# Differential attention, two gated feed-forward layers and a delta-rule mixer, normalised

A Trainium2 kernel in Tile, and a series of changes to it. Each change is traced through the code, then its result is given.

The kernel carries 512 tokens of width 1024, as four blocks of 128 rows, through an attention layer, a feed-forward layer, a mixer, a second feed-forward layer and a final norm. Weights arrive in `raw` tiles and are split into `whi` and `wlo` parts of type float32r, and `mm3` multiplies the parts in three matmuls. The weight pool `wp` has three `raw` slots and four slots each for `whi` and `wlo`; most activations share the 61 slots of tag `w`, and PSUM has eight one-bank tiles. TensorE instructions keep their program order through `manual_schedule`, and a task heap in Python decides where deferred work enters that order. Tile places the other engines' instructions and derives the semaphores from tile accesses; `pin` and `issue_after` add order in chosen places.

## The inputs

The reference program's inputs, by name, type and shape:

~~~text
x: float32 [1, 512, 1024]
l0_norm_g: float32 [1024]
l0_w_in: float32 [1024, 8192]
l0_q_norm_g: float32 [64]
l0_k_norm_g: float32 [64]
l0_lam_q1: float32 [64]
l0_lam_k1: float32 [64]
l0_lam_q2: float32 [64]
l0_lam_k2: float32 [64]
l0_head_norm_g: float32 [128]
l0_w_out: float32 [2048, 1024]
l1_norm_g: float32 [1024]
l1_w_in: float32 [1024, 4096]
l1_lam_re: float32 [128, 64]
l1_lam_im: float32 [128, 64]
l1_log_dt: float32 [128]
l1_b_re: float32 [128, 64, 16]
l1_b_im: float32 [128, 64, 16]
l1_c_re: float32 [128, 16, 64]
l1_c_im: float32 [128, 16, 64]
l1_d: float32 [2048]
l1_w_glu: float32 [2048, 2048]
l1_b_glu: float32 [2048]
l1_w_out: float32 [2048, 1024]
c_2: float32 [1, 1024]
ada_w_2: float32 [1, 1024, 9216]
ada_b_2: float32 [1, 9216]
norm_g_2: float32 [1, 3, 1024]
ffn1_w_in_2: float32 [1, 1024, 5632]
ffn1_w_out_2: float32 [1, 2816, 1024]
ffn2_w_in_2: float32 [1, 1024, 5632]
ffn2_w_out_2: float32 [1, 2816, 1024]
mix_w_in_2: float32 [1, 1024, 6672]
conv_w_2: float32 [1, 4, 3072]
a_log_2: float32 [1, 8]
dt_bias_2: float32 [1, 8]
dn_norm_g_2: float32 [1, 128]
pool_w_2: float32 [1, 4, 128, 128]
pool_scale_2: float32 [1, 512]
pool_proj_2: float32 [1, 512, 1024]
dn_proj_2: float32 [1, 1024, 1024]
mix_w_out_2: float32 [1, 1024, 1024]
final_g_2: float32 [1024]
~~~

## The kernel

This version passes the check below. Parts that the changes do not touch are left out, as marked.

~~~python
import math
import heapq
from contextlib import ExitStack
import concourse.bass as bass
import concourse.tile as tile
from concourse import mybir
from concourse._compat import with_exitstack
F32 = mybir.dt.float32
F32R = mybir.dt.float32r
AF = mybir.ActivationFunctionType
ALU = mybir.AluOpType
AX = mybir.AxisListType
P = 128
S = 512
NT = S // P
D = 1024
KD = D // P
EPS = 1e-6
NEG = -3.0e38
DA_HEADS = 16
BRANCH = 2048
LAM0 = 0.8 - 0.6
SLOPES = [2.0 ** (-8.0 * (i + 1) / DA_HEADS) for i in range(DA_HEADS)]
FFN = 2816
KF = FFN // P
SLOTS = 61
PRIO = 200
DL = dict(ada=21.24, qk=11.18, p0=10.0, wt=6.0, o=14.0, U=10.0, hn=7.73, lev=3.5, ch=2.2, cs=25.33, po=13.74, pr=18.0, T=3.17, la=6, gs=4, gp=5, Ts=6.12, P2=150)
ORDER = ["M1", "M4", "M7", "M6", "M5", "M2", "M3"]
TOTAL = [80, 77, 80, 43]
EXTRA = [4, 0, 0, 0, 0, 1, 0, 1]
class Net:
    def __init__(self, ctx, tc, a):
        self.tc, self.nc, self.a = tc, tc.nc, a
        nc = self.nc
        pool = lambda name, bufs=1, **k: ctx.enter_context(tc.tile_pool(name=name, bufs=bufs, **k))
        self.const = pool("const")
        self.hp = pool("hp")
        self.wp = pool("wp", 4)
        self.wk = pool("wk", SLOTS)
        self.sp = pool("sp", 4)
        self.dram = pool("dram", 1, space=bass.MemoryType.DRAM)
        self.ps = pool("ps", 1, space=bass.MemoryType.PSUM)
        self.now, self.seq, self.tasks = 0.0, 0, []
        self.by_dma = True
        self.mod, self.ada_queue, self.ada_busy, self.scratch = {}, [], False, None
        self.ident = self.const.tile([P, P], F32, name="ident")
        self.mhalf = self.const.tile([P, 8], F32, name="mhalf")
        nc.vector.memset(self.mhalf, -0.5)
        self.x = [None] * NT
    def later(self, delay, fn):
        heapq.heappush(self.tasks, (self.now + delay, self.seq, fn))
        self.seq += 1
    def spend(self, us):
        self.now += us
        while self.tasks and self.tasks[0][0] <= self.now:
            heapq.heappop(self.tasks)[2]()
    def run_until(self, cond):
        while not cond():
            due, _, fn = heapq.heappop(self.tasks)
            self.now = max(self.now, due)
            fn()
    def mm(self, out, a, b, start=True, stop=True, onto=False):
        self.nc.tensor.matmul(out, a, b, start=start, stop=stop, skip_group_check=onto)
        n = math.prod(b.shape[1:])
        self.now += 0.00167 * n if b.dtype == F32 else max(0.107, 0.00042 * n)
    def mm3(self, out, a, b, first, last, onto=False):
        self.mm(out, a[0], b[0], first, False, onto)
        self.mm(out, a[0], b[1], False, False, onto)
        self.mm(out, a[1], b[0], False, last, onto)
    def transpose4(self, out, src):
        for j in range(4):
            self.nc.tensor.transpose(out[:, j * P:(j + 1) * P], src(j), self.ident)
            self.now += 0.11
    def bank(self, name):
        return self.ps.tile([P, 512], F32, tag="b", name=name, bufs=8)
    def tile(self, name, dt=F32):
        return self.wk.tile([P, 512], dt, tag="w", name=name)
    def split(self, hi, lo, src):
        return (self.nc.scalar.copy(hi, src),
                self.nc.vector.tensor_tensor(lo, src, hi.bitcast(F32), op=ALU.subtract))
    def raw_w(self, src, kk, nn):
        raw = self.wp.tile([P, kk, nn], F32, tag="raw", name="raw", bufs=3)
        self.nc.sync.dma_start(raw, src.rearrange("(k p) n -> p k n", p=P))
        return raw
    def load_w(self, src, kk, nn):
        raw = self.raw_w(src, kk, nn)
        if not self.by_dma:
            return self.split_w(raw)
        hi = self.wp.tile([P, kk, nn], F32R, tag="whi", name="whi")
        lo = self.wp.tile([P, kk, nn], F32R, tag="wlo", name="wlo")
        self.nc.scalar.copy(hi, raw)
        self.nc.scalar.mul(lo, hi.bitcast(F32), -1.0)
        self.nc.gpsimd.dma_start(lo, src.rearrange("(k p) n -> p k n", p=P), accum_op=ALU.add)
        return hi, lo
    def split_w(self, raw):
        _, kk, nn = raw.shape
        hi = self.wp.tile([P, kk, nn], F32R, tag="whi", name="whi")
        lo = self.wp.tile([P, kk, nn], F32R, tag="wlo", name="wlo")
        self.split(hi, lo, raw)
        return hi, lo
    def bcast(self, dst, row, eng=None):
        (eng or self.nc.gpsimd).dma_start(dst, row.unsqueeze(0).broadcast_to([P, row.shape[0]]))
    def load_x(self, t):
        self.x[t] = [self.tile("x") for _ in range(2)]
        for i in range(2):
            self.nc.sync.dma_start(self.x[t][i], self.a["x"][0, t * P:(t + 1) * P, i * 512:i * 512 + 512])
    def pin(self, *ins):
        for i in ins:
            self.tc.keep_in_program_order(i)
    def gemm_tok(self, act, kt, w, evict, tail=0, before=None):
        banks = {}
        ng = kt // 2
        def part(g, wt, t):
            if t not in banks:
                banks[t] = self.bank("acc")
            for j in range(2):
# ... lines 118 to 122 left out
        load = lambda g: self.load_w(w[g * 256:(g + 1) * 256, :], 2, 512)
        if ng <= 4 and not tail:
            wts = [load(g) for g in range(ng)]
            for t0 in (0, 2):
# ... lines 127 to 153 left out
    def gemm_col(self, w, kt, mov, evict):
        hi, lo = self.load_w(w, kt, P)
        b = self.bank("acc")
        for k in range(kt):
            self.mm3(b, (hi[:, k, :], lo[:, k, :]), mov(k), k == 0, k == kt - 1)
            self.spend(0)
        evict(b)
# ... lines 161 to 171 left out
    MOVING = dict(M1="B11", M2="B21", M3="B22", M4="T4", M5="T1", M6="T2", M7="T3")
    PLACE = dict(M1=(0, 0), M2=(0, 0), M6=(1, 0), M7=(1, 1), M4=(2, 0), M5=(2, 1), M3=(2, 1))
    def quarter(self, src):
        if self.half is None:
            self.half = [self.wp.tile([P, 8, P], F32R, tag=n, name=n) for n in ("whi", "wlo")]
# ... lines 177 to 182 left out
    def fast_load(self, w):
        nc = self.nc
        raw = [self.wp.tile([P, 4, 256], F32, tag="raw", name="raw", bufs=3) for _ in range(2)]
# ... lines 186 to 188 left out
        S1, S2, S3, S4 = (self.tile(f"S{i + 1}").rearrange("p (k n) -> p k n", k=4) for i in range(4))
# ... lines 190 to 195 left out
    def fast_feat(self, jobs, near=None):
# ... lines 197 to 201 left out
        def load(i):
            st.append(dict(w=self.fast_load(jobs[i][0]), banks={}, n=set()))
        def mul(i, m):
            d, need = st[i], self.MOVING[m]
            b, half = self.PLACE[m]
            if b not in d["banks"]:
                d["banks"][b] = self.bank("acc")
            out = d["banks"][b][:, 256 * half:256 * half + 256]
            self.run_until(lambda: self.parts.get(need, 0) >= 2)
            hi, lo = self.quarter(d["w"][m])
            onto = m in ("M2", "M3")
            for k in range(4):
                self.mm3(out, (hi[:, k, :], lo[:, k, :]), self.quads[need](k), k == 0 and not onto, k == 3, onto)
                self.spend(0)
        def ends(i, m):
            d, bk = st[i], st[i]["banks"]
            add = lambda o, x, y: nc.vector.tensor_tensor(o, x, y, op=ALU.add)
            if m == "M1":
                d["u"], d["d0"], d["d1"] = self.tile("u"), self.tile("d0"), self.tile("d1")
# ... lines 221 to 241 left out
    def hact(self, k, t):
        return tuple(h[:, k, t * P:(t + 1) * P] for h in self.hT)
    def hmov(self, k):
        return self.hT[0][:, k, :], self.hT[1][:, k, :]
    def rstd(self, ssq, n, count, pin=lambda i: None):
        nc = self.nc
        ms = self.sp.tile([P, 8], F32, tag="ms", name="ms")
        pin(nc.vector.tensor_scalar(ms[:, :n], ssq, 1.0 / count, EPS, op0=ALU.mult, op1=ALU.add))
        r = self.sp.tile([P, 8], F32, tag="rs", name="rs")
        pin(nc.gpsimd.tensor_tensor(r[:, :n], ms[:, :n], self.mhalf[:, :n], op=ALU.pow))
        return r[:, :n]
    def norm_start(self, gain, shift, quads=False):
        self.scratch = None
        self.hT = [self.hp.tile([P, KD, S], F32R, tag=f"hT{i}", name=f"hT{i}") for i in range(2)]
        self.gain, self.shift, self.ready = gain, shift, 0
        if not quads:
            return self.norm_tile
        self.parts, self.rows_, self.quads, self.extra, self.late = {}, {}, {}, {}, []
        self.inside = dict(B11=(0, 0), B21=(4, 0), B12=(0, 256), B22=(4, 256), T1=(0, 256))
        for q, (k0, c) in self.inside.items():
            self.quads[q] = lambda k, k0=k0, c=c: tuple(h[:, k0 + k, c:c + 256] for h in self.hT)
        for q in ("T3", "T2", "T4"):
            x = [[self.tile(q, F32R).rearrange("p (k n) -> p k n", k=2) for _ in range(2)] for _ in range(2)]
            self.extra[q] = x
            self.quads[q] = lambda k, x=x: tuple(h[k // 2][:, k % 2, :] for h in x)
        return self.quad_tile
    def norm_reset(self):
        self.ssq = [self.sp.tile([P, 2], F32, tag="ssq", name="ssq") for _ in range(NT)]
    def norm_half(self, t, half):
        self.nc.scalar.activation(self.tile("tmp"), self.x[t][half], AF.Square,
                                  accum_out=self.ssq[t][:, half:half + 1])
    def norm_rstd(self, t):
        s = self.ssq[t]
        self.nc.vector.tensor_tensor(s[:, 0:1], s[:, 0:1], s[:, 1:2], op=ALU.add)
        return self.rstd(s[:, 0:1], 1, D)
    def norm_rows(self, t, r, half):
        nc = self.nc
        h = self.tile("hn")
        nc.vector.scalar_tensor_tensor(h, self.x[t][half], r, self.gain[half], op0=ALU.mult, op1=ALU.mult)
        if self.shift is not None:
            (nc.gpsimd if half else nc.vector).tensor_tensor(h, h, self.shift[half], op=ALU.add)
        return h
# ... lines 284 to 297 left out
    def quad_tile(self, t):
# ... lines 299 to 320 left out
        else:
            p0, p1 = self.rows_[t - 2]
            T = {q: self.tile(q) for q in ("T1", "T2", "T3", "T4")}
            def sums():
                sub = lambda o, x, y, e=nc.vector: e.tensor_tensor(T[o], x, y, op=ALU.subtract)
                sub("T3", h1, h0, nc.gpsimd)
                sub("T1", h0, p0)
                sub("T2", h1, T["T1"])
                sub("T4", p1, T["T2"])
# ... lines 330 to 334 left out
    def gated_add(self, gate, squares, then=None):
        nc = self.nc
        def evict(half, t, bank):
            if half and then:
                with self.tc.high_priority(offset=PRIO):
                    finish(half, t, bank)
                    then(t)
            else:
                finish(half, t, bank)
        def finish(half, t, bank):
            if gate is None:
                nc.vector.tensor_tensor(self.x[t][half], bank, self.x[t][half], op=ALU.add)
            else:
                tmp = self.tile("tmp")
# ... lines 349 to 353 left out
    def ada_init(self):
        nc = self.nc
        self.silu_c = self.const.tile([P, KD], F32, name="silu_c")
        e = self.sp.tile([P, KD], F32, tag="ms", name="ec")
        nc.scalar.activation(e, self.cols[:, 3:11], AF.Exp, scale=-1.0)
        nc.vector.tensor_scalar(e, e, 1.0, None, op0=ALU.add)
        nc.vector.reciprocal(e, e)
        nc.vector.tensor_tensor(self.silu_c, self.cols[:, 3:11], e, op=ALU.mult)
        self.ones = self.const.tile([P, P], F32R, name="ones")
        nc.vector.tensor_scalar(self.ones, self.ident, 0.0, 1.0, op0=ALU.mult, op1=ALU.add)
    def ada(self, s, kind, step, scratch=False):
        nc, a = self.nc, self.a
        dst = self.mod[s, kind] = [None, None]
        if scratch:
            if self.scratch is None:
                self.scratch = [self.hp.tile([P, KD, S], dt, tag=f"hT{i}", name=f"ada{i}") for i, dt in ((0, F32), (1, F32R))]
                self.turn = {}
            sc = self.scratch
        def tile_(name, dt=F32, places=None):
            if not scratch:
                return self.tile(name, dt)
            n = self.turn[name] = self.turn.get(name, -1) + 1
            return sc[0 if dt == F32 else 1][:, places[n % len(places)], :]
        def one(k, half, acc):
            c0 = s * 3 * D + kind * D + half * 512
            raw = tile_("araw", places=(0, 1, 6, 7))
            (nc.gpsimd if scratch else nc.sync).dma_start(raw, a["ada_w_2"][0, k * P:(k + 1) * P, c0:c0 + 512])
            if k == 0:
                acc = tile_("aacc", places=(2, 3))
                nc.vector.tensor_scalar(acc, raw, self.silu_c[:, 0:1], None, op0=ALU.mult)
            else:
                nc.vector.scalar_tensor_tensor(acc, raw, self.silu_c[:, k:k + 1], acc, op0=ALU.mult, op1=ALU.add)
            if k < KD - 1:
                self.later(step, lambda: one(k + 1, half, acc))
                return
            ab = self.tile("ab")
            self.bcast(ab, a["ada_b_2"][0, c0:c0 + 512])
            gb = None
            if kind == 1:
                gb = tile_("gb", places=(4, 5))
                self.bcast(gb, a["norm_g_2"][0, s, half * 512:half * 512 + 512])
            hi, lo = tile_("ahi", F32R, (0, 1)), tile_("alo", F32R, (2, 3))
            self.split(hi, lo, acc)
            self.later(DL["ada"], lambda: go(half, hi, lo, ab, gb))
            if half == 0:
                self.later(step, lambda: one(0, 1, None))
            else:
                self.ada_busy = False
                self.later(step, self.ada_next)
        def go(half, hi, lo, ab, gb):
            b = self.bank("sc")
            self.mm(b, self.ones, hi, True, False)
            self.mm(b, self.ones, lo, False, True)
            nc.vector.tensor_tensor(ab, b, ab, op=ALU.add)
            if kind == 1:
                nc.vector.scalar_tensor_tensor(ab, ab, 1.0, gb, op0=ALU.add, op1=ALU.mult)
            if kind == 2 and s != 1:
                nc.vector.tensor_scalar(ab, ab, 0.5, None, op0=ALU.mult)
            dst[half] = ab
        self.ada_queue.append(lambda: one(0, 0, None))
        self.ada_next()
    def ada_next(self):
        if self.ada_queue and not self.ada_busy:
            self.ada_busy = True
            self.ada_queue.pop(0)()
    def ada_wait(self, *need):
        self.run_until(lambda: all(self.mod[n][1] is not None for n in need))
    def start(self, w):
        nc, pin = self.nc, self.pin
        row = [self.tile("grow") for _ in range(2)]
        one = self.tile("one")
        self.cols, self.rows = (self.const.tile([P, n], F32, name=name) for name, n in (("cols", 192), ("rows", 272)))
        pin(nc.vector.memset(one[:, :P], 1.0))
        for i in range(2):
            pin(nc.gpsimd.memset(row[i], 0.0))
        raws = [[self.tile("raw") for _ in range(2)] for _ in range(NT)]
        def load(g):
            for j in range(2):
                nc.sync.dma_start(raws[g][j], w[(2 * g + j) * P:(2 * g + j + 1) * P, 0:512])
        for i in range(2):
            nc.sync.dma_start(row[i][0:1, :], self.a["l0_norm_g"][i * 512:i * 512 + 512].unsqueeze(0))
        for t in range(NT):
            self.load_x(t)
            if t == 0:
                nc.sync.dma_start(self.ident, self.a["k_ident"])
            if t == 2:
                nc.sync.dma_start(self.cols, self.a["p_cols"])
                self.bcast(self.rows, self.a["p_rows"][0], nc.sync)
            load(t)
        self.norm_reset()
        self.norm_start(None, None)
        gain = [self.bank("sc") for _ in range(2)]
        for i in range(2):
            self.mm(gain[i], one[:, :P], row[i])
        wts, banks, rows = [], {}, {}
        def squares(t):
            for half in range(2):
                pin(nc.scalar.activation(self.tile("tmp"), self.x[t][half], AF.Square,
                                         accum_out=self.ssq[t][:, half:half + 1]))
        def normed(t):
            s = self.ssq[t]
            pin(nc.vector.tensor_tensor(s[:, 0:1], s[:, 0:1], s[:, 1:2], op=ALU.add))
            r = self.rstd(s[:, 0:1], 1, D, pin)
            rows[t] = [self.tile("hn") for _ in range(2)]
            for half in range(2):
                pin(nc.vector.scalar_tensor_tensor(rows[t][half], self.x[t][half], r, gain[half], op0=ALU.mult, op1=ALU.mult))
        def weights(g):
            hi = self.wp.tile([P, 2, 512], F32R, tag="whi", name="whi")
            lo = self.wp.tile([P, 2, 512], F32R, tag="wlo", name="wlo")
            for j in range(2):
                self.anchor_act = nc.scalar.copy(hi[:, j, :], raws[g][j])
                pin(self.anchor_act)
            wts.append((hi, lo))
        def lows(g):
            for j in range(2):
                hi, lo = (x[:, j, :] for x in wts[g])
                self.anchor = nc.vector.tensor_tensor(lo, raws[g][j], hi.bitcast(F32), op=ALU.subtract)
                pin(self.anchor)
        def turned(t):
            for half in range(2):
                b = self.bank("sc")
                self.transpose4(b, lambda j: rows[t][half][:, j * P:(j + 1) * P])
                ks, ts_ = slice(4 * half, 4 * half + 4), slice(t * P, (t + 1) * P)
                pin(*self.split(self.hT[0][:, ks, ts_], self.hT[1][:, ks, ts_], b.rearrange("p (k n) -> p k n", k=4)))
            self.ready += 1
        def product(t, g):
            if t not in banks:
                banks[t] = self.bank("acc")
            for j in range(2):
                k = 2 * g + j
                self.mm3(banks[t], self.hact(k, t), (wts[g][0][:, j, :], wts[g][1][:, j, :]), k == 0, k == KD - 1)
# ... lines 485 to 514 left out
        for g in range(4):
            product(3, g)
        self.first = banks
    def params(self, gq, gk, hg, lam, nlam):
        nc = self.nc
        ls = self.const.tile([P, 2], F32, name="ls")
        nc.vector.scalar_tensor_tensor(gq, gq, -0.125, gk, op0=ALU.mult, op1=ALU.mult)
        nc.vector.tensor_scalar(hg, hg, 1.0 - LAM0, None, op0=ALU.mult)
        for i in range(2):
            nc.vector.tensor_tensor_reduce(lam[2 * i], lam[2 * i], lam[2 * i + 1], scale=1.0, scalar=0.0,
                                           op0=ALU.mult, op1=ALU.add, accum_out=ls[:, i:i + 1])
        nc.scalar.activation(ls, ls, AF.Exp)
        nc.vector.tensor_tensor(nlam, ls[:, 1:2], ls[:, 0:1], op=ALU.subtract)
        nc.vector.tensor_scalar(nlam, nlam, -LAM0, None, op0=ALU.add)
        self.ada_init()
    def attention_layer(self):
        nc, a, sp = self.nc, self.a, self.sp
        small = lambda name, n=1: self.const.tile([P, n], F32, name=name)
        w = a["l0_w_in"]
        self.start(w)
        d3 = self.tile("d3")
        nc.gpsimd.dma_start(d3, a["k_d3"])
        cols, rows = self.cols, self.rows
        gq, gk, hg = (cols[:, i:i + 1] for i in range(3))
        lam = [rows[:, 64 * i:64 * i + 64] for i in range(4)]
        after = self.tc.issue_after
        with after(self.anchor.ins), after(self.anchor_act.ins):
            self.params(gq, gk, hg, lam, nlam := small("nlam"))
        q_, k_, v_, z_, o_, og_, av_ = {}, {}, {}, {}, {}, {}, {}
        done = dict(attn=-1, og=0)
        def qk(g, which):
            lo_, hi_ = slice(0, 64), slice(64, P)
            own, other = (lo_, hi_), (hi_, lo_)
            tiles = lambda name: [[self.tile(name, F32R) for _ in range(4)] for _ in range(2)]
            dst = tiles("qkT")
            if which == 0:
                los = [self.tile("qkl", F32R) for _ in range(4)]
                q_[g] = dst
            else:
                los = tiles("qkl")
                k_[g] = dst, los
            raws = {}
            def across(out, src):
                nc.sync.dma_start(out.bitcast(F32), src.bitcast(F32))
            def evict(t, bank):
                raw = self.tile("qraw")
                nc.scalar.copy(raw, bank)
                sq = self.tile("sq")
                nc.scalar.activation(sq, raw, AF.Square)
                ss = sp.tile([P, 8], F32, tag="ss8", name="ss8")
                nc.vector.tensor_reduce(ss, sq.rearrange("p (h d) -> p h d", d=64), axis=AX.X, op=ALU.add)
                r = self.rstd(ss, 8, 64)
                r3 = raw.rearrange("p (h d) -> p h d", d=64)
                nc.gpsimd.tensor_tensor(r3, r3, r.unsqueeze(2).broadcast_to([P, 8, 64]), op=ALU.mult)
                if which == 0:
                    self.later(DL["qk"] + 1.5 * t, lambda: query(t, raw))
                    return
                raws[t] = raw
                if t == NT - 1:
                    for h in range(4):
                        self.later(DL["qk"] + 1.5 * h, lambda h=h: key(h))
            def query(t, raw):
                b = self.bank("tr")
                self.transpose4(b, lambda h: raw[:, h * P:(h + 1) * P])
                for m in range(2):
                    o = own[m]
                    nc.scalar.activation(dst[m][t][o], b[o], AF.Copy, scale=gq[o])
                for m in range(2):
                    o = own[m]
                    nc.vector.scalar_tensor_tensor(los[t][o], b[o], gq[o], dst[m][t][o].bitcast(F32), op0=ALU.mult,
                                                   op1=ALU.subtract)
                    across(dst[m][t][other[m]], los[t][o])
            def key(h):
                b = self.bank("tr")
                self.transpose4(b, lambda t: raws[t][:, h * P:(h + 1) * P])
                for m in range(2):
                    o = own[m]
                    nc.scalar.copy(dst[m][h][o], b[o])
                    across(dst[m][h][other[m]], dst[m][h][o])
                for m in range(2):
                    o = own[m]
                    nc.vector.tensor_tensor(los[m][h][o], b[o], dst[m][h][o].bitcast(F32), op=ALU.subtract)
                    across(los[m][h][other[m]], los[m][h][o])
            c0 = which * BRANCH + g * 512
            if g == which == 0:
                for t in range(NT):
                    evict(t, self.first[t])
                return
            self.gemm_tok(self.hact, KD, w[:, c0:c0 + 512], evict)
        def vg(g):
            v_[g] = [self.tile("v") for _ in range(NT)]
            self.gemm_tok(self.hact, KD, w[:, 2 * BRANCH + g * 512:2 * BRANCH + g * 512 + 512],
                          lambda t, bank: nc.scalar.copy(v_[g][t], bank))
        def zg(g):
            z = [self.tile("z") for _ in range(4)]
            for i in range(2):
                c0 = 3 * BRANCH + g * 512 + i * 256
                self.gemm_feat(w[:, c0:c0 + 256], lambda n, bank: nc.scalar.copy(z[2 * i + n], bank))
            for t in z:
                nc.scalar.activation(t, t, AF.Silu)
            z_[g] = z
            for i in range(4):
                if 4 * g + i in o_:
                    self.later(2.0 + 1.5 * i, lambda h=4 * g + i: og(h))
        def attn(g, total):
            step = [total / 4 * f for f in (0.13, 0.20, 0.29, 0.38)]
            def head(h):
                bias = self.tile("bias")
                nc.scalar.mul(bias, d3, -SLOPES[h])
                st = sp.tile([P, 2, NT], F32, tag="st", name="st")
                rs = sp.tile([P, 2, NT], F32, tag="rsum", name="rsum")
                unit(h, 0, bias, st, rs)
            def unit(h, b, bias, st, rs):
                L = P * (b + 1)
                qs, (kh, kl) = q_[g], k_[g]
                hs = slice(h % 4 * P, h % 4 * P + P)
                W = max(L, 256)
                mn = sp.tile([P, 2], F32, tag="mx", name="mn")
                p_ = []
                for m in range(2):
# ... lines 635 to 637 left out
                    pt = self.tile(f"p{m}")
# ... lines 639 to 645 left out
                co = sp.tile([P, 1], F32, tag="co", name="co")
# ... lines 647 to 653 left out
            def trans(h, b, p0, rs):
# ... lines 655 to 658 left out
                wt = self.tile("wt")
                nc.scalar.copy(wt[:, :P * (b + 1)], tr[:, :P * (b + 1)])
                self.later(DL["wt"], lambda: weigh(h, b, wt, rs))
            def weigh(h, b, wt, rs):
# ... lines 663 to 669 left out
                o = self.tile("o")
                o3 = o.rearrange("p (b n) -> p b n", b=NT)
                bc = lambda r: r.unsqueeze(2).broadcast_to([P, NT, P])
                nc.vector.tensor_tensor(o3, av.rearrange("p (b n) -> p b n", b=NT), bc(rs[:, 0, :]), op=ALU.mult)
                sq = self.tile("sq")
                nc.scalar.activation(sq, o, AF.Square)
                ss = sp.tile([P, NT], F32, tag="ss4", name="ss4")
                nc.vector.tensor_reduce(ss, sq.rearrange("p (b n) -> p b n", b=NT), axis=AX.X, op=ALU.add)
                r = self.rstd(ss, NT, P)
                nc.gpsimd.tensor_tensor(o3, o3, bc(r), op=ALU.mult)
                o_[h] = o
                if g in z_:
# ... lines 682 to 685 left out
        def og(h):
            tr = self.bank("tr")
            self.transpose4(tr, lambda b: o_[h][:, b * P:(b + 1) * P])
            f = self.tile("ogf")
            nc.vector.scalar_tensor_tensor(f, tr, hg, z_[h // 4][h % 4], op0=ALU.mult, op1=ALU.mult)
            og_[h] = (self.tile("oghi", F32R), self.tile("oglo", F32R))
            self.split(*og_[h], f)
# ... lines 693 to 703 left out
        def attn_done(g):
            self.run_until(lambda: done["attn"] >= g)
        qk(0, 0)
        qk(0, 1)
        vg(0)
        attn(0, TOTAL[0])
        zg(0)
        self.ada(0, 0, 6)
# ... lines 712 to 723 left out
        for t in range(NT):
            self.load_x(t)
        wo(0)
        qk(3, 0)
# ... lines 728 to 737 left out
    def ffn(self, s, win, wout, nxt):
        nc = self.nc
        sg, gT, gs = {}, {}, {}
        def gate(i):
            def done(bank, d0, d1):
                for o, d in ((d0[:, :256], bank), (d1, d1), (d0[:, 256:], d0[:, 256:])):
                    nc.scalar.activation(o, d, AF.Silu)
                sg[i] = d0, d1
            return done
        def up(i):
            def done(bank, *d):
                c = slice(0, 256), slice(256, 512)
                nc.vector.tensor_tensor(d[0][:, c[0]], bank, sg[i][0][:, c[0]], op=ALU.mult)
                nc.gpsimd.tensor_tensor(d[1], d[1], sg[i][1], op=ALU.mult)
                nc.gpsimd.tensor_tensor(d[0][:, c[1]], d[0][:, c[1]], sg[i][0][:, c[1]], op=ALU.mult)
                for n in range(2):
                    gT[2 * i + n] = d[n]
            return done
        self.by_dma = False
        if s == 2:
            self.ada(2, 2, 3.0)
        wts = [self.load_w(win[g * 512:(g + 1) * 512, c0:c0 + 256], 4, 256) for c0 in (0, FFN) for g in range(2)]
        sta = lambda n: lambda k: tuple(x[:, k % 4, n % 2 * P:n % 2 * P + P] for x in wts[n // 2 * 2 + k // 4])
        first = [self.tile("d0") for _ in range(2)]
        sg[0] = first
        def ev_up(n, bank):
            gT[n] = sg[0][n]
            nc.vector.tensor_tensor(gT[n], bank, gT[n], op=ALU.mult)
# ... lines 766 to 768 left out
        def split_g(k):
            if k not in gs:
                gs[k] = self.tile("gs", F32R), self.tile("gs", F32R)
                self.split(*gs[k], gT[k])
        def act(k, t):
            split_g(k)
            return tuple(g[:, t * P:(t + 1) * P] for g in gs[k])
# ... lines 776 to 778 left out
        if s == 0:
            self.ada(1, 0, 2.5, True)
            self.ada(1, 1, 2.5, True)
        self.ada_wait((s, 2))
        self.norm_reset()
        for half in range(2):
            ev = self.gated_add(self.mod[s, 2], True, self.lazily(nxt) if half else None)
            self.gemm_tok(act, KF, wout[:, half * 512:half * 512 + 512], lambda t, b: ev(half, t, b), 4 if half else 0)
    def lazily(self, make):
        fn = []
        def call(t):
            if not fn:
                fn.append(make())
            fn[0](t)
        return call
    def next_norm(self, s):
        self.ada_wait((s, 0), (s, 1))
        return self.norm_start(self.mod[s, 1], self.mod[s, 0], s != 1)
    def mixer(self):
        nc, a, sp = self.nc, self.a, self.sp
        H = 8
        win = a["mix_w_in_2"][0]
        C = self.const
# ... lines 802 to 804 left out
        small = lambda name, n=NT: sp.tile([P, n], F32, tag=f"sm{n}", name=name, bufs=24 if n == NT else 4)
        cst = self.tile("cst")
# ... lines 807 to 813 left out
        Q_ = [self.tile(f"Q{i}") for i in range(3)]
        for q in Q_:
            nc.gpsimd.memset(q, 0.0)
        G = lambda name: C.tile([P, H, NT], F32, name=name)
        beta, gc, egc = G("beta"), G("gc"), G("egc")
        gdram = self.dram.tile([H, S], F32, name="gdram")
        fl = lambda x: x.rearrange("p h t -> p (h t)")
        st = {"gates": False, "qkv": -1, "delta": -1, "og": 0}
        def ev_ba(bank):
            ba = self.tile("ba")
            nc.scalar.copy(ba[:16], bank[:16, :])
            self.later(1.5, lambda: ba_trans(ba))
        def ba_trans(ba):
# ... lines 827 to 831 left out
            work = self.tile("gwork")
# ... lines 833 to 855 left out
            def cumsum():
                cs = self.bank("sc")
                self.mm(cs[:, :32], tri, fl(y))
                nc.vector.tensor_copy(fl(gc), cs[:, :32])
                nc.scalar.activation(egc, gc, AF.Exp)
                self.later(1.0, rows)
            def rows():
                tr2 = self.bank("sc")
                nc.tensor.transpose(tr2[:32, :P], fl(gc), self.ident)
                gt = self.tile("gt")
                nc.vector.tensor_copy(gt[:32, :P], tr2[:32, :P])
                nc.gpsimd.dma_start(gdram.rearrange("h (t n) -> (h t) n", n=P), gt[:32, :P])
                st["gates"] = True
            self.later(DL["cs"], cumsum)
        conv_out = {}
        def ev_conv(n):
            def ev(bank):
                r = self.tile("cvr")
                nc.scalar.copy(r, bank)
                y = self.tile("cvy")
# ... lines 876 to 882 left out
        def conv(n):
            self.gemm_col(win[:, 512 + n * P:512 + (n + 1) * P], KD, self.hmov, ev_conv(n))
        def mm4(out, a_, b_, t0=0, cols=lambda x: x):
            for t in range(t0, NT):
                self.mm(cols(out[:, sl(t)]), a_[:, sl(t)], cols(b_[:, sl(t)]))
        def delta(h):
            yq, yk, yv = conv_out[h], conv_out[8 + h], conv_out[16 + h]
            d = {}
            def decays():
                row = self.tile("row")
                self.bcast(row, gdram[h], nc.gpsimd)
                E, ET, er = self.tile("E"), self.tile("ET"), self.tile("er")
# ... lines 895 to 901 left out
                self.later(4.0, lambda: exps(row, E, ET, er, egl, ekd))
            def exps(row, E, ET, er, egl, ekd):
                nc.scalar.activation(er, row, AF.Exp)
                nc.scalar.activation(egl, ch(row)[:, :, P - 1], AF.Exp)
# ... lines 906 to 909 left out
            def products():
# ... lines 911 to 913 left out
                kt = self.tile("kt")
                nc.scalar.copy(kt, trk)
                sq = self.tile("sq")
# ... lines 917 to 920 left out
                sq = self.tile("sq")
# ... lines 922 to 930 left out
                nc.gpsimd.tensor_tensor(bB, b2, egc[:, h, :], op=ALU.mult)
                rqs = small("rqs")
                nc.gpsimd.tensor_scalar(rqs, rq, P ** -0.5, None, op0=ALU.mult)
                d.update(kt=kt, bv=bv, b2=b2, bB=bB, rqs=rqs)
                self.later(2.0, products2)
            def products2():
                E, ET, b2, kt = d["E"], d["ET"], d["b2"], d["kt"]
                kk = self.bank("sc")
                mm4(kk, yk, yk)
                for t in range(NT):
                    nc.vector.scalar_tensor_tensor(E[:, sl(t)], kk[:, sl(t)], b2[:, t:t + 1], E[:, sl(t)], op0=ALU.mult, op1=ALU.mult)
                substitution()
                qk = self.bank("sc")
                mm4(qk, yk, yq)
                nc.vector.tensor_tensor(ET, qk, ET, op=ALU.mult)
                kd = self.tile("kd")
# ... lines 947 to 950 left out
            def values():
                trv = self.bank("sc")
                self.transpose4(trv, lambda t: yv[:, sl(t)])
                vb = self.tile("vb")
                for t in range(NT):
                    nc.scalar.activation(vb[:, sl(t)], trv[:, sl(t)], AF.Copy, scale=d["bv"][:, t:t + 1])
                d["vb"] = vb
            def substitution():
                A = d["E"]
                tmp = self.tile("abd")
                nc.vector.tensor_tensor(ch(tmp), ch(A), bmask.unsqueeze(1).broadcast_to([P, NT, P]), op=ALU.mult)
                Ac = sp.tile([P, NT, 16], F32, tag="Ac", name="Ac", bufs=1)
                nc.vector.tensor_reduce(Ac, tmp.rearrange("p (t b j) -> p t j b", t=NT, b=8), axis=AX.X, op=ALU.add)
                La = [self.tile("La").rearrange("p (i t j) -> p i t j", i=8, t=NT) for _ in range(2)]
                xs = sp.tile([P, NT, 16], F32, tag="xs", name="xs", bufs=1)
                pr = sp.tile([P, NT, 16], F32, tag="pr", name="pr", bufs=1)
                with self.tc.issue_after(self.anchor.ins):
                    nc.vector.tensor_copy(xs, delta0.unsqueeze(1).broadcast_to([P, NT, 16]))
                def shuffles(i0):
                    for i in range(max(i0, 1), i0 + 4):
                        nc.vector.stream_shuffle(La[i // 8][:, i % 8], Ac, [i] * 16 + [16 + i] * 16)
                    self.later(0.7, (lambda: shuffles(i0 + 4)) if i0 < 12 else (lambda: solve(0)))
                def solve(j0):
                    for j in range(j0, min(j0 + 3, 15)):
                        for i0, i1, L in ((j + 1, 8, La[0]), (max(j + 1, 8), 16, La[1])):
                            if i0 < i1:
                                o8 = i0 // 8 * 8
                                nc.vector.tensor_tensor(pr[:, :, i0:i1], L[:, i0 - o8:i1 - o8, :, j].rearrange("p i t -> p t i"),
                                                        xs[:, :, j:j + 1].broadcast_to([P, NT, i1 - i0]), op=ALU.mult)
                        nc.vector.tensor_tensor(xs[:, :, j + 1:], xs[:, :, j + 1:], pr[:, :, j + 1:], op=ALU.subtract)
                    self.later(0.7, (lambda: solve(j0 + 3)) if j0 < 12 else expand)
                def expand():
                    U = self.tile("U")
                    b8 = lambda x, n: x.unsqueeze(n).broadcast_to([P, NT, 8, 16])
                    nc.vector.tensor_tensor(U.rearrange("p (t b i) -> p t b i", t=NT, b=8), b8(xs, 2),
                                            b8(bmask.rearrange("p (b i) -> p b i", b=8), 1), op=ALU.mult)
                    d["U"] = U
                    self.later(DL["U"], lambda: inverse(0))
                self.later(2.0, lambda: shuffles(0))
            def inverse(lev):
                s = 16 << lev
                odd = lambda x: x.rearrange("p (u two s) -> p u two s", two=2, s=s)[:, :, 1, :]
                A, U, Q = d["E"], d["U"], Q_[lev]
                qp = self.bank("sc")
                mm4(qp, A, U, cols=odd)
                na = 4 // (1 << lev)
                msk = mq[lev].rearrange("p (a s) -> p a s", s=s).unsqueeze(1).broadcast_to([P, NT, na, s])
                v4 = lambda x: x.rearrange("p (t a two s) -> p t a two s", t=NT, two=2, s=s)[:, :, :, 1, :]
                nc.vector.tensor_tensor(v4(Q), v4(qp), msk, op=ALU.mult)
                xp = self.bank("sc")
                self.transpose4(xp, lambda t: U[:, sl(t)])
                X = self.tile("X")
                nc.scalar.copy(X, xp)
                def second():
                    up = self.bank("sc")
                    mm4(up, X, Q, cols=odd)
                    nc.vector.tensor_tensor(odd(U), odd(U), odd(up), op=ALU.subtract)
                    self.later(DL["lev"], (lambda: inverse(lev + 1)) if lev < 2 else weights)
                self.later(DL["lev"], second)
            def weights():
                wp_ = self.bank("sc")
                mm4(wp_, d["kt"], d["U"], 1)
                wT = self.tile("wT")
# ... lines 1014 to 1017 left out
            def chunk(t, S_):
# ... lines 1019 to 1022 left out
                vn = sp.tile([P, P], F32, tag="vn", name="vn", bufs=2)
                nc.scalar.copy(vn, vp[:, :P])
                self.later(DL["ch"], lambda: chunk2(t, S_, vn))
            def chunk2(t, S_, vn):
# ... lines 1027 to 1030 left out
                if t < NT - 1:
                    up = self.bank("av")
                    self.mm(up[:, :P], d["kd"][:, sl(t)], vn)
                    nS = sp.tile([P, P], F32, tag="S", name="S", bufs=2)
# ... lines 1035 to 1041 left out
            def finish():
                o = self.tile("o")
                nc.scalar.copy(o, d["ob"])
                sq = self.tile("sq")
# ... lines 1046 to 1055 left out
            def gate(o):
                tr = self.bank("sc")
                self.transpose4(tr, lambda t: o[:, sl(t)])
                nc.vector.scalar_tensor_tensor(og_[h], tr, dng, og_[h], op0=ALU.mult, op1=ALU.mult)
                st["og"] += 1
# ... lines 1061 to 1063 left out
        def zcol(h):
            og_[h] = self.tile("z")
            self.gemm_col(win[:, 3584 + h * P:3584 + (h + 1) * P], KD, self.hmov,
                          lambda bank: nc.scalar.activation(og_[h], bank, AF.Silu))
        yT, m1 = {}, {}
        def pool_branch(g):
            W = 16
            s0 = self.tile("xp")
            self.gemm_col(win[:, g * P:(g + 1) * P], KD, self.hmov, lambda bank: nc.scalar.copy(s0, bank))
            cur = s0
            for i in range(g + 1):
                nx = self.tile("xw")
# ... lines 1076 to 1079 left out
            po = self.tile("po")
# ... lines 1081 to 1084 left out
            pw = self.tile("pw")[:, :P]
            nc.gpsimd.dma_start(pw, a["pool_w_2"][0, g])
            def go():
                b = self.bank("av")
                self.mm(b, pw, po)
                nc.vector.tensor_scalar(po, b, psc[:, g:g + 1], None, op0=ALU.mult)
                yT[g] = (self.tile("yT", F32R), self.tile("yT", F32R))
                self.split(*yT[g], po)
            self.later(DL["po"], go)
        def gcol(n):
            m1[n] = self.tile("m1")
            self.gemm_col(win[:, 4624 + n * P:4624 + (n + 1) * P], KD, self.hmov,
                          lambda bank: nc.scalar.activation(m1[n], bank, AF.Sigmoid))
        def yacol(n):
            self.gemm_col(a["pool_proj_2"][0, :, n * P:(n + 1) * P], 4, lambda k: yT[k],
                          lambda bank: nc.vector.tensor_tensor(m1[n], bank, m1[n], op=ALU.mult))
# ... lines 1101 to 1105 left out
        def scol(n):
            sg[n] = self.tile("sg")
            c0 = 5648 + n * P
            self.gemm_col(win[:, c0:c0 + P], KD, self.hmov, lambda bank: nc.scalar.activation(sg[n], bank, AF.Sigmoid))
# ... lines 1110 to 1132 left out
        oT = [self.hp.tile([P, KD, S], F32R, tag=f"hT{i}", name=f"oT{i}") for i in range(2)]
# ... lines 1134 to 1136 left out
        for n in range(KD):
            def ev(bank):
                nc.vector.tensor_tensor(sg[n], bank, sg[n], op=ALU.mult)
                nc.vector.tensor_tensor(sg[n], sg[n], m1[n], op=ALU.add)
                mT[n] = (self.tile("mT", F32R), self.tile("mT", F32R))
                self.split(*mT[n], sg[n])
# ... lines 1143 to 1150 left out
    def final(self, out):
        nc = self.nc
        gain = [self.tile("gain") for _ in range(2)]
# ... lines 1154 to 1156 left out
        def store(t):
            r = self.norm_rstd(t)
            for half in range(2):
                h = self.norm_rows(t, r, half)
                nc.sync.dma_start(out[0, t * P:(t + 1) * P, half * 512:half * 512 + 512], h)
        return store
@with_exitstack
def tile_kernel(ctx, tc, out, **a):
    net = Net(ctx, tc, a)
    with tc.manual_schedule(engines={tc.nc.tensor.engine}):
        net.attention_layer()
        net.ffn(0, a["ffn1_w_in_2"][0], a["ffn1_w_out_2"][0], lambda: net.next_norm(1))
        net.mixer()
        net.ffn(2, a["ffn2_w_in_2"][0], a["ffn2_w_out_2"][0], lambda: net.final(out))
_INS = [
# ... lines 1172 to 1174 left out
_ROWS = ["l0_lam_q1", "l0_lam_k1", "l0_lam_q2", "l0_lam_k2", "a_log_2", "dt_bias_2"]
_SMALL = _ROWS + ["l0_q_norm_g", "l0_k_norm_g", "l0_head_norm_g", "c_2", "conv_w_2", "dn_norm_g_2", "pool_scale_2"]
# ... lines 1177 to 1181 left out
    def pairs(s):
        m = (p // s % 2 == 0) & (f // s == p // s + 1)
        return m.reshape(P, -1, 2, s)[:, :, 1, :].reshape(P, 64)
# ... lines 1185 to 1190 left out
def packed(inputs):
# ... lines 1192 to 1195 left out
    cols = [
        np.tile(g["l0_q_norm_g"], 2)[:, None], np.tile(g["l0_k_norm_g"], 2)[:, None], g["l0_head_norm_g"][:, None],
# ... lines 1198 to 1203 left out
def kernel(**inputs):
# ... lines 1205 to 1212 left out
    for n, v in data.items():
        arrays[f"in_{n}_dram"] = v
        aps[n] = nc.dram_tensor(f"in_{n}_dram", v.shape, mybir.dt.from_np(v.dtype), kind="ExternalInput").ap()
    out = nc.dram_tensor("out_0_dram", (1, S, D), F32, kind="ExternalOutput").ap()
# ... lines 1217 to 1221 left out
~~~

## The check

Each version is built for the chip and then run in the instruction-level simulator with its race detector on. The run must end, and the outputs must be finite and agree with the reference within bounds. A version can fail by a data race (a PSUM bank conflict among them), a semaphore race, a deadlock, NaN or inf, wrong values, a read of memory that it has not written, or a refusal by the build. The simulator fills memory that was never written with NaN and refuses most reads of bytes that still belong to an earlier tile. Tile gives a tile its slot at its first write; tiles of one tag take their slots in the order in which the code first writes them, while other ready work may be reordered; a deadlock over slots is found when the kernel is built.

## Change 1, to the kernel above

~~~diff
--- before.py
+++ after.py
@@ -42,7 +42,6 @@
         self.dram = pool("dram", 1, space=bass.MemoryType.DRAM)
         self.ps = pool("ps", 1, space=bass.MemoryType.PSUM)
         self.now, self.seq, self.tasks = 0.0, 0, []
-        self.by_dma = True
         self.mod, self.ada_queue, self.ada_busy, self.scratch = {}, [], False, None
         self.ident = self.const.tile([P, P], F32, name="ident")
         self.mhalf = self.const.tile([P, 8], F32, name="mhalf")
@@ -84,15 +83,7 @@
         self.nc.sync.dma_start(raw, src.rearrange("(k p) n -> p k n", p=P))
         return raw
     def load_w(self, src, kk, nn):
-        raw = self.raw_w(src, kk, nn)
-        if not self.by_dma:
-            return self.split_w(raw)
-        hi = self.wp.tile([P, kk, nn], F32R, tag="whi", name="whi")
-        lo = self.wp.tile([P, kk, nn], F32R, tag="wlo", name="wlo")
-        self.nc.scalar.copy(hi, raw)
-        self.nc.scalar.mul(lo, hi.bitcast(F32), -1.0)
-        self.nc.gpsimd.dma_start(lo, src.rearrange("(k p) n -> p k n", p=P), accum_op=ALU.add)
-        return hi, lo
+        return self.split_w(self.raw_w(src, kk, nn))
     def split_w(self, raw):
         _, kk, nn = raw.shape
         hi = self.wp.tile([P, kk, nn], F32R, tag="whi", name="whi")
@@ -422,7 +413,6 @@
         nc, pin = self.nc, self.pin
         row = [self.tile("grow") for _ in range(2)]
         one = self.tile("one")
-        self.cols, self.rows = (self.const.tile([P, n], F32, name=name) for name, n in (("cols", 192), ("rows", 272)))
         pin(nc.vector.memset(one[:, :P], 1.0))
         for i in range(2):
             pin(nc.gpsimd.memset(row[i], 0.0))
@@ -436,9 +426,6 @@
             self.load_x(t)
             if t == 0:
                 nc.sync.dma_start(self.ident, self.a["k_ident"])
-            if t == 2:
-                nc.sync.dma_start(self.cols, self.a["p_cols"])
-                self.bcast(self.rows, self.a["p_rows"][0], nc.sync)
             load(t)
         self.norm_reset()
         self.norm_start(None, None)
@@ -461,14 +448,12 @@
             hi = self.wp.tile([P, 2, 512], F32R, tag="whi", name="whi")
             lo = self.wp.tile([P, 2, 512], F32R, tag="wlo", name="wlo")
             for j in range(2):
-                self.anchor_act = nc.scalar.copy(hi[:, j, :], raws[g][j])
-                pin(self.anchor_act)
+                pin(nc.scalar.copy(hi[:, j, :], raws[g][j]))
             wts.append((hi, lo))
         def lows(g):
             for j in range(2):
                 hi, lo = (x[:, j, :] for x in wts[g])
-                self.anchor = nc.vector.tensor_tensor(lo, raws[g][j], hi.bitcast(F32), op=ALU.subtract)
-                pin(self.anchor)
+                pin(nc.vector.tensor_tensor(lo, raws[g][j], hi.bitcast(F32), op=ALU.subtract))
         def turned(t):
             for half in range(2):
                 b = self.bank("sc")
@@ -515,18 +500,6 @@
         for g in range(4):
             product(3, g)
         self.first = banks
-    def params(self, gq, gk, hg, lam, nlam):
-        nc = self.nc
-        ls = self.const.tile([P, 2], F32, name="ls")
-        nc.vector.scalar_tensor_tensor(gq, gq, -0.125, gk, op0=ALU.mult, op1=ALU.mult)
-        nc.vector.tensor_scalar(hg, hg, 1.0 - LAM0, None, op0=ALU.mult)
-        for i in range(2):
-            nc.vector.tensor_tensor_reduce(lam[2 * i], lam[2 * i], lam[2 * i + 1], scale=1.0, scalar=0.0,
-                                           op0=ALU.mult, op1=ALU.add, accum_out=ls[:, i:i + 1])
-        nc.scalar.activation(ls, ls, AF.Exp)
-        nc.vector.tensor_tensor(nlam, ls[:, 1:2], ls[:, 0:1], op=ALU.subtract)
-        nc.vector.tensor_scalar(nlam, nlam, -LAM0, None, op0=ALU.add)
-        self.ada_init()
     def attention_layer(self):
         nc, a, sp = self.nc, self.a, self.sp
         small = lambda name, n=1: self.const.tile([P, n], F32, name=name)
@@ -534,12 +507,21 @@
         self.start(w)
         d3 = self.tile("d3")
         nc.gpsimd.dma_start(d3, a["k_d3"])
-        cols, rows = self.cols, self.rows
+        cols, rows = small("cols", 192), small("rows", 272)
+        nc.sync.dma_start(cols, a["p_cols"])
+        self.bcast(rows, a["p_rows"][0], nc.sync)
+        self.cols, self.rows = cols, rows
         gq, gk, hg = (cols[:, i:i + 1] for i in range(3))
         lam = [rows[:, 64 * i:64 * i + 64] for i in range(4)]
-        after = self.tc.issue_after
-        with after(self.anchor.ins), after(self.anchor_act.ins):
-            self.params(gq, gk, hg, lam, nlam := small("nlam"))
+        nc.vector.scalar_tensor_tensor(gq, gq, -0.125, gk, op0=ALU.mult, op1=ALU.mult)
+        nc.vector.tensor_scalar(hg, hg, 1.0 - LAM0, None, op0=ALU.mult)
+        ls, nlam = small("ls", 2), small("nlam")
+        for i in range(2):
+            nc.vector.tensor_tensor_reduce(lam[2 * i], lam[2 * i], lam[2 * i + 1], scale=1.0, scalar=0.0,
+                                           op0=ALU.mult, op1=ALU.add, accum_out=ls[:, i:i + 1])
+        nc.scalar.activation(ls, ls, AF.Exp)
+        nc.vector.tensor_tensor(nlam, ls[:, 1:2], ls[:, 0:1], op=ALU.subtract)
+        nc.vector.tensor_scalar(nlam, nlam, -LAM0, None, op0=ALU.add)
         q_, k_, v_, z_, o_, og_, av_ = {}, {}, {}, {}, {}, {}, {}
         done = dict(attn=-1, og=0)
         def qk(g, which):
@@ -705,6 +687,7 @@
             self.run_until(lambda: done["attn"] >= g)
         qk(0, 0)
         qk(0, 1)
+        self.ada_init()
         vg(0)
         attn(0, TOTAL[0])
         zg(0)
@@ -753,7 +736,6 @@
                 for n in range(2):
                     gT[2 * i + n] = d[n]
             return done
-        self.by_dma = False
         if s == 2:
             self.ada(2, 2, 3.0)
         wts = [self.load_w(win[g * 512:(g + 1) * 512, c0:c0 + 256], 4, 256) for c0 in (0, FFN) for g in range(2)]
@@ -964,8 +946,7 @@
                 La = [self.tile("La").rearrange("p (i t j) -> p i t j", i=8, t=NT) for _ in range(2)]
                 xs = sp.tile([P, NT, 16], F32, tag="xs", name="xs", bufs=1)
                 pr = sp.tile([P, NT, 16], F32, tag="pr", name="pr", bufs=1)
-                with self.tc.issue_after(self.anchor.ins):
-                    nc.vector.tensor_copy(xs, delta0.unsqueeze(1).broadcast_to([P, NT, 16]))
+                nc.vector.tensor_copy(xs, delta0.unsqueeze(1).broadcast_to([P, NT, 16]))
                 def shuffles(i0):
                     for i in range(max(i0, 1), i0 + 4):
                         nc.vector.stream_shuffle(La[i // 8][:, i % 8], Ac, [i] * 16 + [16 + i] * 16)
~~~

The change makes `load_w` always use `split_w`, loads `cols` and `rows` only after `start`, inlines `params` without ordering edges, and calls `ada_init` after the first two `qk` calls. Two things are to be checked: whether the unpinned parameter instructions and the `xs` copy can be placed anywhere their data allows without a circular wait, and whether every reader of `self.cols` and `self.ones` follows their writes.

The tiles `cols`, `rows`, `ls` and `nlam` come from `const`, each under its own tag. The parameter instructions on VectorE and ScalarE write only into these tiles and read only these tiles. They therefore wait for two sync DMAs and for each other in one direction: reduces, `Exp`, subtraction. The `xs` copy takes the one slot of tag `xs`, which nothing else uses; a later head's copy waits for the previous head's multiply in `expand`, and that chain needs no later copy. No circle passes through these instructions.

`nc.sync.dma_start(cols, a["p_cols"])` fills `cols` before `gq`, `gk` and `hg` are sliced, so each printed reader depends on it. `ada_init` reads `self.cols[:, 3:11]`, clear of columns 0 and 2 that are rewritten. Its `e` needs one of four `ms` slots, freed by `rstd` calls whose matmuls stand earlier on TensorE. `self.ada(0, 0, 6)` follows `ada_init`, so `go` reads `self.ones` after its write.

In `split_w` the subtraction holds `raw` until `wlo` is free. `mm3` last reads both parts in neighbouring matmuls, and where `lo` is the later one, that matmul adds no operand but `lo` itself, so that slot arrives.

Verdict: it passes the check.

Result: the version passed the check.

## Change 2, to the kernel above

~~~diff
--- before.py
+++ after.py
@@ -42,7 +42,6 @@
         self.dram = pool("dram", 1, space=bass.MemoryType.DRAM)
         self.ps = pool("ps", 1, space=bass.MemoryType.PSUM)
         self.now, self.seq, self.tasks = 0.0, 0, []
-        self.by_dma = True
         self.mod, self.ada_queue, self.ada_busy, self.scratch = {}, [], False, None
         self.ident = self.const.tile([P, P], F32, name="ident")
         self.mhalf = self.const.tile([P, 8], F32, name="mhalf")
@@ -84,15 +83,7 @@
         self.nc.sync.dma_start(raw, src.rearrange("(k p) n -> p k n", p=P))
         return raw
     def load_w(self, src, kk, nn):
-        raw = self.raw_w(src, kk, nn)
-        if not self.by_dma:
-            return self.split_w(raw)
-        hi = self.wp.tile([P, kk, nn], F32R, tag="whi", name="whi")
-        lo = self.wp.tile([P, kk, nn], F32R, tag="wlo", name="wlo")
-        self.nc.scalar.copy(hi, raw)
-        self.nc.scalar.mul(lo, hi.bitcast(F32), -1.0)
-        self.nc.gpsimd.dma_start(lo, src.rearrange("(k p) n -> p k n", p=P), accum_op=ALU.add)
-        return hi, lo
+        return self.split_w(self.raw_w(src, kk, nn))
     def split_w(self, raw):
         _, kk, nn = raw.shape
         hi = self.wp.tile([P, kk, nn], F32R, tag="whi", name="whi")
@@ -753,7 +744,6 @@
                 for n in range(2):
                     gT[2 * i + n] = d[n]
             return done
-        self.by_dma = False
         if s == 2:
             self.ada(2, 2, 3.0)
         wts = [self.load_w(win[g * 512:(g + 1) * 512, c0:c0 + 256], 4, 256) for c0 in (0, FFN) for g in range(2)]
~~~

The change removes `by_dma` and the accumulating DMA, so that every `load_w` computes `lo` by the VectorE subtraction in `split_w`. Two things are to be checked: whether each `raw` slot, now held until that subtraction, is released without a circular wait against the fixed TensorE order, and whether the `issue_after` edges on `self.anchor` and `self.anchor_act` stay consistent with the added VectorE work.

A `raw` slot, one of three, is now read by `self.nc.scalar.copy(hi, src)` and by the subtraction into `lo`. The copy needs a `whi` slot and the subtraction a `wlo` slot, four of each, taken in pairs. `mm3` reads both parts of a weight within three consecutive matmuls: the last reads of `hi` and `lo` are the second and third, in either order. The third opens no bank and adds only `a[1]`: where the weight is `a`, that is its own `lo`, and where the weight is `b`, its `lo` has already had its last read. So once a `whi` slot is freed, its `wlo` partner is free or follows in the fixed TensorE order. Beyond its own load and copy, the subtraction thus waits only for earlier matmuls, and `raw` is released. In `gemm_tok` with `KD` = 8, four loads fill exactly four pairs.

`self.anchor` and `self.anchor_act` are instructions of `start`, which read `raws` from `wk`. Both `issue_after` blocks run later in the program, so their edges point only forward. The added subtractions stand outside those blocks and are not pinned; they get no `issue_after` edge.

The value is still `src` minus `hi`, written by VectorE into an `F32R` tile, and every matmul that reads `lo` depends on that write.

Verdict: it passes the check.

Result: the version passed the check.

## Change 3, to the kernel above

~~~diff
--- before.py
+++ after.py
@@ -753,7 +753,6 @@
                 for n in range(2):
                     gT[2 * i + n] = d[n]
             return done
-        self.by_dma = False
         if s == 2:
             self.ada(2, 2, 3.0)
         wts = [self.load_w(win[g * 512:(g + 1) * 512, c0:c0 + 256], 4, 256) for c0 in (0, FFN) for g in range(2)]
@@ -964,8 +963,7 @@
                 La = [self.tile("La").rearrange("p (i t j) -> p i t j", i=8, t=NT) for _ in range(2)]
                 xs = sp.tile([P, NT, 16], F32, tag="xs", name="xs", bufs=1)
                 pr = sp.tile([P, NT, 16], F32, tag="pr", name="pr", bufs=1)
-                with self.tc.issue_after(self.anchor.ins):
-                    nc.vector.tensor_copy(xs, delta0.unsqueeze(1).broadcast_to([P, NT, 16]))
+                nc.vector.tensor_copy(xs, delta0.unsqueeze(1).broadcast_to([P, NT, 16]))
                 def shuffles(i0):
                     for i in range(max(i0, 1), i0 + 4):
                         nc.vector.stream_shuffle(La[i // 8][:, i % 8], Ac, [i] * 16 + [16 + i] * 16)
~~~

The change leaves `by_dma` true after attention, so the weights that `ffn` and `mixer` pass to `load_w` also use the accumulating DMA, and removes the `issue_after` edge from the `xs` copy. Two things are to be checked: whether each accumulating DMA into `lo` is ordered after `scalar.mul` and before the matmuls without a circular wait on the GpSimd queue, and whether the `xs` copy needs only its data and slot dependencies.

In `load_w`, `lo` is first written by `scalar.mul` from `hi`, then read and rewritten by the GpSimd DMA with `accum_op=ALU.add`, then read by `mm3`. Each access touches the same tile, so Tile orders multiply, DMA and matmuls by semaphores. The Trainium skill, "DMA: Bandwidth & Descriptors", assigns accumulation and the cast to float32r to this queue and demands that no other access of those bytes overlap; none does. The sum of `-hi` and the source is the intended remainder.

The DMA takes no new slot: `lo` already has one of four `wlo` slots from the multiply. It waits for an instruction already placed on ScalarE, and that one waits for `hi` and slots freed by earlier matmuls. GpSimd work that those matmuls need is work that the DMA waits for in turn, so it does not stand behind the DMA on GpSimd, and `raw` is released by the copy into `hi` alone.

The `xs` copy reads `delta0` and needs the single `xs` slot. Only `substitution` uses this tag; its last reader is the multiply in `expand`, which needs no later head's copy. An early first copy keeps a slot that no other tag wants.

Verdict: it passes the check.

Result: the version passed the check.
